# A change to a kernel

A Trainium2 kernel in raw Bass. Each change is traced through the code before it is run; then its result is given, and at the end why.

## The inputs

From the reference program:

~~~python
D_MODEL = 1024
BATCH = 1
SEQ = 512
DEPTH = 2
DEC_BATCH = 8
DEC_SEQ = 1
PAST_LEN = 4096
PAGE_SIZE = 128
N_META = 16
CHUNK = 128
RET_HEADS = 4
RET_DK = 256
RET_DV = 512
RET_QK = RET_HEADS * RET_DK
RET_V = RET_HEADS * RET_DV
ROPE_BASE = 10000.0
RW_HEADS = 16
RW_N = 64
RW_C = RW_HEADS * RW_N
LORA_W = 64
LORA_A = 64
LORA_V = 32
LORA_G = 128
RWKV_IN = 3 * RW_C + LORA_W + LORA_A + LORA_G
C_IN = 2 * RET_QK + 2 * RET_V + RWKV_IN + 2 * D_MODEL
D_FF = ((8 * D_MODEL + 3 * 256 - 1) // (3 * 256)) * 256
NORM_EPS = 1e-6
LNX_EPS = 64e-5
kernel_name = 'retnet_rwkv7_parallel_hybrid_step'
_drawn_inputs = setup_inputs
def setup_inputs(seed: int = 0) -> dict:
    key = jax.random.key(seed)
    ks = jax.random.split(key, 32)
    f32 = jnp.float32
    def nrm(k, shape, scale):
        return jax.random.normal(k, shape, f32) * scale
    return {
        'x_prompt': nrm(ks[0], (BATCH, SEQ, D_MODEL), 1.0),
        'x_sample': nrm(ks[1], (DEC_BATCH, DEC_SEQ, D_MODEL), 1.0),
        'state_ret': nrm(ks[2], (DEPTH, DEC_BATCH, RET_HEADS, RET_DK, RET_DV), 0.3),
        'state_wkv': nrm(ks[3], (DEPTH, DEC_BATCH, RW_HEADS, RW_N, RW_N), 0.5),
        'state_shift': nrm(ks[4], (DEPTH, DEC_BATCH, RWKV_IN), 1.0),
        'meta_tokens': nrm(ks[5], (N_META, D_MODEL), 1.0),
        'norm_gain': 1.0 + nrm(ks[6], (DEPTH, 4, D_MODEL), 0.05),
        'w_in': nrm(ks[7], (DEPTH, D_MODEL, C_IN), D_MODEL ** -0.5),
        'w_ret_out': nrm(ks[8], (DEPTH, RET_V, D_MODEL), RET_V ** -0.5),
        'w_rwkv_out': nrm(ks[9], (DEPTH, RW_C, D_MODEL), RW_C ** -0.5),
        'w_out': nrm(ks[10], (DEPTH, D_MODEL, D_MODEL), D_MODEL ** -0.5),
        'rwkv_mu': jax.random.uniform(ks[11], (DEPTH, RWKV_IN), f32),
        'rwkv_w0': -2.0 + nrm(ks[12], (DEPTH, RW_C), 1.0),
        'rwkv_w2': nrm(ks[13], (DEPTH, LORA_W, RW_C), 0.5 * LORA_W ** -0.5),
        'rwkv_a0': nrm(ks[14], (DEPTH, RW_C), 0.1),
        'rwkv_a2': nrm(ks[15], (DEPTH, LORA_A, RW_C), 0.5 * LORA_A ** -0.5),
        'rwkv_g2': nrm(ks[16], (DEPTH, LORA_G, RW_C), LORA_G ** -0.5),
        'rwkv_kk': 0.85 + nrm(ks[17], (DEPTH, RW_C), 0.05),
        'rwkv_ka': 1.0 + nrm(ks[18], (DEPTH, RW_C), 0.05),
        'rwkv_rk': nrm(ks[19], (DEPTH, RW_C), 0.1),
        'rwkv_lnx_w': 1.0 + nrm(ks[20], (DEPTH, RW_C), 0.05),
        'rwkv_lnx_b': nrm(ks[21], (DEPTH, RW_C), 0.02),
        'rwkv_v0': 1.0 + nrm(ks[22], (DEPTH - 1, RW_C), 0.1),
        'rwkv_v1': nrm(ks[23], (DEPTH - 1, RW_C, LORA_V), RW_C ** -0.5),
        'rwkv_v2': nrm(ks[24], (DEPTH - 1, LORA_V, RW_C), 0.5 * LORA_V ** -0.5),
        'ffn_w1': nrm(ks[25], (DEPTH, D_MODEL, D_FF), D_MODEL ** -0.5),
        'ffn_w3': nrm(ks[26], (DEPTH, D_MODEL, D_FF), D_MODEL ** -0.5),
        'ffn_w2': nrm(ks[27], (DEPTH, D_FF, D_MODEL), D_FF ** -0.5),
    }
def setup_inputs(seed=0):
    import zlib
    import numpy as np
    out = dict(_drawn_inputs(seed))
    spreads = {}
    factors = {'rwkv_lnx_b': 3.514}
    for name, (base, spread) in spreads.items():
        noise = np.random.default_rng([zlib.crc32(name.encode()), seed]).standard_normal(out[name].shape)
        drawn = base * np.exp(spread * noise) if base else spread * noise
        out[name] = jnp.asarray(drawn.astype(out[name].dtype))
    for name, factor in factors.items():
        out[name] = (out[name] * factor).astype(out[name].dtype)
    return out
~~~

## The kernel

This version passes the check below. Parts that the changes do not touch are left out, as marked.

~~~python
import math
import numpy as np
import concourse.bass as bass
from concourse import mybir
F32 = mybir.dt.float32
F32R = mybir.dt.float32r
ALU = mybir.AluOpType
ACT = mybir.ActivationFunctionType
P = 128
DEPTH, D_MODEL, SEQ, N_META, NB = 2, 1024, 512, 16, 8
KT = D_MODEL // P
TP = SEQ + N_META
T = TP + NB
HALF = T // 2
NC = 5
L = 2 * math.ceil(TP / NC / 2)
CH = [(c * L, min(L, TP - c * L)) for c in range(NC)]
HB = TP // 2
RH, DK, DV = 4, 256, 512
WH, WN = 16, 64
# ... lines 21 to 27 left out
TAB = {}
# ... lines 29 to 33 left out
    TAB[_n] = (_at, _w)
    _at += _w
NTAB = _at
# ... lines 37 to 85 left out
class Count:
    def __init__(self, known):
        self.known = known
        self.per = dict(known.get("per", {}))
        self.now, self.sems, self.new = {}, {}, {}
    def add(self, name, event, by=1):
        self.now[name] = self.now.get(name, 0) + by
        assert event not in self.new, event
        self.new[event] = (name, self.now[name])
        return self.sems[name], by
    def after(self, *event):
        name, value = self.known.get(event, (next(iter(self.sems)), 1))
        return self.sems[name], value
# ... lines 99 to 102 left out
def program(nc, d, known):
    C = Count(known)
# ... lines 105 to 114 left out
        C.sems[n] = nc.alloc_semaphore(n)
# ... lines 116 to 137 left out
    arena = sb("arena", 6 * KT * T)
# ... lines 139 to 142 left out
    tab = sb("tab", NTAB)
    par = sb("par", NPAR)
    lora = sb("lora", 4 * 1024 + KT * 32)
    low = sb("low", 2 * T)
    gd = sb("gd", T)
    rows = sb("rows", 3 * KT * NC + KT * NB)
    ps = nc.alloc_psum_tensor("ps", [P, 8, 512], F32)[:]
    def tb(name, rows_=P):
        a, w = TAB[name]
        return tab[0:rows_, a:a + w]
# ... lines 153 to 190 left out
    r_, k_, v_, w_, a_, kk_ = six
    tmp = [cut(yy, i * 540, 540) for i in range(7)]
# ... lines 193 to 195 left out
    mats = {}
    for n in ("X", "D", "AT", "DT", "Gak", "Grb", "Grk"):
        mats[n] = cut(xx, at, 8, L, rows_=L); at += 8 * L
# ... lines 199 to 225 left out
    def slot(name):
        return slots.get(name, 0)
# ... lines 228 to 232 left out
    def tensor_engine(pe):
        with pe.Fori(0, DEPTH) as l:
            state = {"tile": 0, "use": 0}
            order = []
            def take(name):
                n = state["use"]
                state["use"] += 1
                order.append(name)
                new_slots[name] = n % 4
                if n >= 4:
                    pe.wait_ge(*C.after("free", order[n - 4]))
                return n % 4
            def mm(phase, ins, *event):
                ins.then_inc(*C.add(f"pe_{phase}", event))
                C.new["tiles before", event] = state["tile"]
            def dense(phase, name, rhs, kt, ready=None):
                s = take(name)
                high, low_ = rhs
                for i in range(kt):
# ... lines 252 to 256 left out
                    if t % GROUP == 0:
                        pe.wait_ge(*C.after("w low", g))
# ... lines 259 to 268 left out
                    C.new["tiles before", ("mm", name)] = state["tile"]
# ... lines 270 to 292 left out
            for h in range(RH):
# ... lines 294 to 296 left out
                for c2 in range((NC + 1) // 2):
                    s = take(("vt", h, c2))
                    for c in range(min(2, NC - 2 * c2)):
                        c0, n = CH[2 * c2 + c]
# ... lines 301 to 304 left out
                for c4 in range(2):
                    s = take(("kt", h, c4))
                    for c in range(4 * c4, min(4 * c4 + 4, NC)):
                        for i in range(2):
                            a = (c % 2) * DK + i * P
                            c0, n = CH[c]
# ... lines 311 to 335 left out
                def query(b):
                    s = new_slots["so", h, b]
                    pe.wait_ge(*C.after("state", h, b))
                    for i in range(4):
                        for j in range(2):
                            ins = pe.matmul(ps[:, 2 * s, i:i + 1], st[b % 4][:, j, i * P:(i + 1) * P],
                                            q[:, j, TP + b:TP + b + 1], start=(j == 0), stop=(j == 1))
                    mm("ret", ins, "sample out", h, b)
# ... lines 344 to 350 left out
                for i in range(4):
                    s = take(("pv", h, i))
                    for j in range(NC):
                        if i == 0:
                            pe.wait_ge(*C.after("scores", h, j))
                        for half in range(2):
# ... lines 357 to 359 left out
                            n = CH[j][1]
# ... lines 361 to 363 left out
                    mm("ret", ins, "mm", ("pv", h, i))
# ... lines 365 to 367 left out
                s = take(("st", h))
                pe.wait_ge(*C.after("k rows", h))
                for i in range(2):
                    for c in range(NC):
                        n = CH[c][1]
                        ins = pe.matmul(ps[:, 2 * s + i, :], k_tok[0:n, c, i * P:(i + 1) * P], v_tok[0:n, c, :],
                                        start=(c == 0), stop=(c == NC - 1))
                mm("ret", ins, "mm", ("st", h))
                pe.wait_ge(*C.after("o square sum", h, 3))
                small("ret", ("on", h), [tb("mean_v")], [o_sq[:, 0, :]])
            for b in range(KT // 2):
                dense("mix", ("gw", b), xp, KT)
            for b in range(KT):
                dense("mix", ("gr", b), xp, KT)
                dense("mix", ("ro", b), split_o, 16, (lambda i: ("o low", i)) if b == 0 else None)
            for b in range(KT // 2, KT):
                dense("mix", ("gw", b), xp, KT)
            for b in range(2):
                dense("wkv", ("rw", 24 + b), xp, KT)
            for b in range(KT):
                dense("wkv", ("rw", 16 + b), xp, KT)
            pe.wait_ge(*C.after("lora in"))
            dense("wkv", ("rw", 8), xp, KT)
            pe.wait_ge(*C.after("shifted", 23))
            v1 = cut(lora, 4096, KT, 32)
            small("wkv", "v1", [v1[:, i, :] for i in range(KT)], [v_[:, i, :] for i in range(KT)], 32)
            def rest(b):
                dense("wkv", ("rw", b), xp, KT)
                if b == 0:
# ... lines 397 to 415 stand in the diff
                    pe.wait_ge(*C.after("s kk", b))
                    mm("scan", pe.matmul(ps[:, 2 * s, :], tb("blk"), cut(yy, 2 * W1, W1), start=True, stop=True),
                       "mm", ("sk", b))
                if x_ == 3:
                    s = take(("sv", b))
                    pe.wait_ge(*C.after("v diag", b))
                    mm("scan", pe.matmul(ps[:, 2 * s, :], tb("blk"), cut(yy, 3 * W1, W1), start=True, stop=True),
                       "mm", ("sv", b))
                if x_ == 5:
                    s = take(("sy", b))
                    pe.wait_ge(*C.after("ws new", b))
                    for hp in range(KT):
                        for e in range(2):
                            lo = slice(e * WN, (e + 1) * WN)
# ... lines 430 to 456 stand in the diff
                            i = 4 * half + j
                            ins = pe.matmul(ps[0:n, 2 * s, j * n:(j + 1) * n], mats[lhs][0:n, i, 0:n],
                                            mats[rhs][0:n, i, 0:n], start=True, stop=True)
                        mm("scan", ins, "mm", (name, u, half))
                    def turned(lv, half):
                        pe.wait_ge(*C.after("DT", u, half, lv))
                        s = take((f"D{lv}", u, half))
                        for j in range(4):
                            ins = pe.transpose(ps[0:n, 2 * s, j * n:(j + 1) * n], mats["DT"][0:n, 4 * half + j, 0:n],
# ... lines 466 to 475 stand in the diff
                        fill.pop(0)()
                        turned(lv, 1)
                        for half in range(2):
                            pe.wait_ge(*C.after("D", u, half, lv))
                            four(f"X{lv}", "AT", "D", half)
                        for half in range(2):
                            pe.wait_ge(*C.after("X", u, half, lv))
                            four(f"T{lv}", "X", "DT", half)
                        if 2 * c + o < NB:
                            sample_step(x_, 2 * c + o)
                    s = take(("C", u))
                    pe.wait_ge(*C.after("s mid", u))
                    for j in range(4):
                        pe.matmul(ps[0:n, 2 * s, j * P:(j + 1) * P], kk_[:, 4 * o + j, cs],
                                  s_mid[:, j].rearrange("p a b -> p (a b)"), start=True, stop=False)
                        for e in range(2):
                            hs = slice(e * WN, (e + 1) * WN)
                            ins = pe.matmul(ps[0:n, 2 * s, j * P + e * WN:j * P + (e + 1) * WN],
                                            mats["Gak"][0:n, 4 * e + j, 0:n], toks["Vt"][0:n, j, hs],
                                            start=False, stop=(e == 1))
                    mm("scan", ins, "mm", ("C", u))
                    sy = take(("Y", u))
                    for j in range(4):
                        pe.matmul(ps[:, 2 * sy, j * n:(j + 1) * n], s_mid[:, j].rearrange("p a b -> p (a b)"),
                                  r_[:, 4 * o + j, cs], start=(j == 0), stop=False, skip_group_check=True)
                    def add_y(lhs, m, last):
                        for j in range(4):
                            for e in range(2):
                                hs = slice(e * WN, (e + 1) * WN)
                                ins = pe.matmul(ps[hs, 2 * sy, j * n:(j + 1) * n], lhs(j, e, hs),
                                                mats[m][0:n, 4 * e + j, 0:n], start=False,
                                                stop=(last and j == 3), skip_group_check=True)
                        return ins
                    add_y(lambda j, e, hs: toks["Vt"][0:n, j, hs], "Grk", False)
                    pe.wait_ge(*C.after("C done", u))
                    pe.wait_ge(*C.after("DT", u, 1, 128))
                    s = take(("U", u))
                    for j in range(4):
                        for e in range(2):
                            i = 2 * j + e
                            ins = pe.matmul(ps[0:n, 2 * s, i * WN:(i + 1) * WN], mats["DT"][0:n, 4 * e + j, 0:n],
                                            c_tok[0:n, i, :], start=True, stop=True)
                    mm("scan", ins, "mm", ("U", u))
                    pe.wait_ge(*C.after("U done", u))
                    s = take(("S", u))
                    for j in range(4):
                        dst = ps[:, 2 * s, j * P:(j + 1) * P]
                        pe.matmul(dst, toks["Kt"][0:n, j, :], toks["Vt"][0:n, j, :], start=True, stop=False)
# ... lines 524 to 529 stand in the diff
            pe.wait_ge(*C.after("sy done", NB - 1))
            pe.wait_ge(*C.after("g low"))
            for b in range(-2, KT):
                if b + 2 < KT:
                    small("out", ("mu", b + 2), [tb("blk")], [r_[:, b + 2, :]])
                if 0 <= b + 1 < KT:
                    pe.wait_ge(*C.after("yc squared", b + 1))
                    small("out", ("va", b + 1), [tb("blk")], [k_[:, b + 1, :]])
                if b >= 0:
                    small("out", ("gg", b), [lora[:, 2048 + b * P:2048 + (b + 1) * P]], [low[:, T:2 * T]])
            for b in range(KT):
                dense("out", ("wo", b), split_r, KT, (lambda i: ("r low", i)) if b == 0 else None)
            for b in range(KT):
                dense("out", ("mo", b), split_y, KT, (lambda i: ("y low", i)) if b == 0 else None)
# ... lines 544 to 548 left out
            for b in range(KT):
                dense("ffn", ("f2", b), split_h, FK, (lambda i: ("hidden low", i)) if b == 0 else None)
# ... lines 551 to 553 left out
    def scalar_engine(act):
        with act.Fori(0, DEPTH) as l:
            def do(phase, ins, *event):
                ins.then_inc(*C.add(f"act_{phase}", event))
                act.wait_ge(*C.last(f"act_{phase}"))
            groups = {"next": 0}
            def split_weights(name):
                until = min(known.get(("tiles before", ("mm", name)), 0) // GROUP + 3, NGROUPS)
                for g in range(groups["next"], until):
                    n = g * GROUP // LOAD
                    if g * GROUP % LOAD == 0:
                        act.wait_ge(C.sems[f"w_full{n % 2}"], 16 * (n // 2 + 1))
                    if g >= 3:
                        act.wait_ge(*C.after("w used", g - 3))
                    a = g * GROUP % LOAD * P
                    act.activation(w_parts[:, g % 3, 0, :], ring[:, n % 2, a:a + GROUP * P], ACT.Copy).then_inc(
                        *C.add("act_split", ("w high", g)))
                    groups["next"] = g + 1
            def got(name):
                split_weights(name)
                act.wait_ge(*C.after("mm", name))
            def square(n, src, i):
                do("norm", act.activation(sq_at[n][:, i, :], src[:, i, :], ACT.Square), "squared", n, i)
            def high(phase, dst, src, *event):
                do(phase, act.activation(dst, src, ACT.Copy), *event)
# ... lines 579 to 582 left out
            def rsqrt(phase, buf, name, eps, scale=1.0):
                got(name)
                e = TAB["eps"][0] + eps
                do(phase, act.activation(wide(buf), bank2(name), ACT.Ln, bias=tab[:, e:e + 1], scale=scale), "free", name)
                do(phase, act.activation(buf, buf, ACT.Exp, scale=-0.5), "rsqrt", name)
# ... lines 588 to 592 left out
            for h in range(RH):
                for i in range(4):
                    got((f"v{i}", h))
                    if i == 0 and h:
                        act.wait_ge(*C.after("mm", ("on", h - 1)))
# ... lines 598 to 613 left out
                for c4 in range(2):
# ... lines 615 to 617 left out
                    for c in cl:
# ... lines 619 to 621 left out
                        do("ret", act.activation(k_tok[0:n, c, :], ps[0:n, 2 * s + (c % 4) // 2, a:a + DK], ACT.Copy,
                                                 scale=tab[0:n, kd:kd + 1]), "k row", h, c)
# ... lines 624 to 633 left out
                def sample_out(b):
                    act.wait_ge(*C.after("sample out", h, b))
# ... lines 636 to 669 left out
            for b in range(KT):
# ... lines 671 to 674 left out
                split_weights(("ro", b))
# ... lines 676 to 680 left out
            do("wkv", act.activation(tmp[0][:, 0:1], tab[:, TAB["id"][0]:TAB["id"][0] + 1], ACT.Copy, scale=0.0), "z0")
            do("wkv", act.activation(tmp[1][:, 0:1], tab[:, TAB["id"][0]:TAB["id"][0] + 1], ACT.Copy, scale=0.0), "z1")
            seen = []
            def raw(i):
# ... lines 685 to 689 left out
                do("wkv", act.activation(wide(tmp[n % 2][:, 1:T + 1]), bank2(("rw", i)), ACT.Copy), "free", ("rw", i))
                do("wkv", act.activation(sh_new[:, i, :], tmp[n % 2][:, TP:T + 1], ACT.Copy), "shift kept", i)
# ... lines 692 to 694 left out
            do("wkv", act.activation(low[0:64, 0:T], low[0:64, 0:T], ACT.Tanh), "tanh")
# ... lines 696 to 699 left out
            act.wait_ge(*C.after("low zero"))
            do("wkv", act.activation(wide(low[0:32, T:2 * T]), bank2("v1", 32), ACT.Copy), "v low")
            C.new["free", "v1"] = C.new["v low",]
            for b in range(KT):
                if b:
                    raw(8 + b)
                raw(b)
                got(("w", b))
                do("wkv", act.activation(wide(w_[:, b, :]), bank2(("w", b)), ACT.Sigmoid, bias=pr("w0", b)),
                   "free", ("w", b))
                got(("a", b))
                do("wkv", act.activation(wide(a_[:, b, :]), bank2(("a", b)), ACT.Sigmoid, bias=pr("a0", b)),
                   "free", ("a", b))
                got(("vm", b))
                if b:
                    act.wait_ge(*C.after("kk", b - 1))
                do("wkv", act.activation(wide(tmp[3][:, 0:T]), bank2(("vm", b)), ACT.Sigmoid, bias=pr("v0", b)),
                   "free", ("vm", b))
                if b == KT - 1:
# ... lines 719 to 735 stand in the diff
                    def token_rows(tok):
                        got((tok, u))
                        s = slot((tok, u))
                        do("scan", act.activation(toks[tok][0:n].rearrange("p a b -> p (a b)"), ps[0:n, 2 * s, :], ACT.Copy),
                           "free", (tok, u))
                    if u == (0, 0):
                        act.wait_ge(*C.after("scaled", KT - 1))
                    token_rows("Vt")
                    for lv in LEVELS:
                        for half in range(2):
                            name = (f"D{lv}", u, half)
                            got(name)
                            s = slot(name)
                            do("scan", act.activation(mats["D"][0:n, 4 * half:4 * half + 4, 0:n],
                                                      ps[0:n, 2 * s, 0:4 * n].rearrange("p (a b) -> p a b", b=n), ACT.Copy),
                               "D", u, half, lv)
                            C.new["free", name] = C.new["D", u, half, lv]
# ... lines 753 to 757 left out
                    s = slot(("C", u))
                    do("scan", act.activation(c_tok[0:n].rearrange("p a b -> p (a b)"), ps[0:n, 2 * s, :], ACT.Copy),
                       "C done", u)
                    C.new["free", ("C", u)] = C.new["C done", u]
                    got(("U", u))
                    s = slot(("U", u))
                    do("scan", act.activation(u_tok[0:n].rearrange("p a b -> p (a b)"), ps[0:n, 2 * s, :], ACT.Copy),
                       "U done", u)
                    C.new["free", ("U", u)] = C.new["U done", u]
                    got(("Y", u))
                    s = slot(("Y", u))
                    do("scan", act.activation(r_[:, 4 * o:4 * o + 4, c0:c0 + n],
                                              ps[:, 2 * s, 0:4 * n].rearrange("p (a b) -> p a b", b=n), ACT.Copy),
                       "Y done", u)
                    C.new["free", ("Y", u)] = C.new["Y done", u]
            def yc_square(b):
                act.wait_ge(*C.after("yc", b))
                do("out", act.activation(k_[:, b, :], r_[:, b, :], ACT.Square), "yc squared", b)
# ... lines 776 to 778 left out
            for b in range(-2, KT):
                if b + 2 < KT:
                    yc_square(b + 2)
                if 0 <= b + 1 < KT:
                    rsqrt("out", k_[:, b + 1, :], ("va", b + 1), 1, 1.0 / WN)
# ... lines 784 to 786 left out
            for b in range(KT):
                split_weights(("wo", b))
# ... lines 789 to 803 left out
            for b in range(FK):
# ... lines 805 to 808 left out
                if b >= 3:
                    act.wait_ge(*C.after("hidden low", b - 3))
# ... lines 811 to 820 left out
    def vector_engine(vec):
        with vec.Fori(0, DEPTH) as l:
            def do(phase, ins, *event):
                ins.then_inc(*C.add(f"vec_{phase}", event))
                vec.wait_ge(*C.last(f"vec_{phase}"))
            def got(name):
                vec.wait_ge(*C.after("mm", name))
            def mul(phase, out, a, b, *event):
                do(phase, vec.tensor_tensor(out, a, b, ALU.mult), *event)
# ... lines 830 to 837 left out
            def norm_add(n, src, gain):
                vec.wait_ge(*C.after("rsqrt", (n,)))
# ... lines 840 to 843 left out
            def norm_split(n, gain):
# ... lines 845 to 849 left out
                vec.wait_ge(*C.after("rsqrt", (n,)))
# ... lines 851 to 865 left out
            for h in range(RH):
# ... lines 867 to 927 left out
                vec.wait_ge(*C.after("rsqrt", ("on", h)))
# ... lines 929 to 932 left out
            for i in range(16):
                vec.wait_ge(*C.after("o high", i))
                low_part("mix", split_o, i, o_all[:, i, :], "o low", i)
# ... lines 936 to 938 left out
            for b in range(KT):
                vec.wait_ge(*C.after("free", ("gr", b)))
                got(("ro", b))
                mul("mix", wide(y[:, b, :]), bank2(("ro", b)), wide([rope_a, rope_b][b % 2]), "free", ("ro", b))
            seen = []
            vec.wait_ge(*C.after("shift in"))
            def shift(i, dst):
# ... lines 946 to 948 left out
                rw = tmp[n % 2]
                do("wkv", vec.tensor_tensor(tmp[2][:, 0:TP], rw[:, 0:TP], rw[:, 1:TP + 1], ALU.subtract), "diff", i)
                do("wkv", vec.tensor_tensor(tmp[2][:, TP:T], sh_in[:, i, :], rw[:, TP + 1:T + 1], ALU.subtract), "diff s", i)
                do("wkv", vec.scalar_tensor_tensor(dst, tmp[2][:, 0:T], pr("mu", i), rw[:, 1:T + 1], ALU.mult, ALU.add),
                   "shifted", i)
            shift(24, low[:, 0:T])
# ... lines 955 to 957 left out
            EM = math.exp(-0.5)
            for b in range(KT):
                shift(8 + b, k_[:, b, :])
                shift(b, r_[:, b, :])
                vec.wait_ge(*C.after("free", ("w", b)))
                do("wkv", vec.tensor_scalar(tmp[2][:, 0:T], w_[:, b, :], -EM, None, ALU.mult), "log decay", b)
                do("wkv", vec.tensor_tensor_scan(tmp[6][:, 0:NC * L], tb("keep"), tmp[2][:, 0:NC * L], 0.0, ALU.mult, ALU.add),
                   "summed", b)
                cum = tmp[6][:, 0:NC * L].rearrange("p (c t) -> p c t", t=L)
                r0 = b * 3 * NC
                do("wkv", vec.tensor_copy(rows[:, r0:r0 + NC], cum[:, :, L // 2]), "mid", b)
                do("wkv", vec.tensor_copy(rows[:, 3 * KT * NC + b * NB:3 * KT * NC + (b + 1) * NB], tmp[2][:, TP:T]),
                   "sample decay", b)
                do("wkv", vec.tensor_tensor(cum, cum, bc(rows[:, r0:r0 + NC], L), ALU.subtract), "from mid", b)
                do("wkv", vec.tensor_copy(rows[:, r0 + NC:r0 + 2 * NC], cum[:, :, L - 1]), "ends", b)
                do("wkv", vec.tensor_copy(rows[:, r0 + 2 * NC - 1:r0 + 2 * NC], tmp[6][:, TP - 1:TP]), "end", b)
                do("wkv", vec.tensor_tensor(w_[:, b, 0:TP], tmp[6][:, 0:TP], tmp[2][:, 0:TP], ALU.subtract), "e", b)
# ... lines 975 to 977 left out
                do("wkv", vec.tensor_tensor(tmp[4][:, 0:T], kk_[:, b, :], v_[:, b, :], ALU.subtract), "vf - v", b)
                mul("wkv", tmp[4][:, 0:T], tmp[4][:, 0:T], tmp[3][:, 0:T], "vf part", b)
                do("wkv", vec.tensor_tensor(v_[:, b, :], v_[:, b, :], tmp[4][:, 0:T], ALU.add), "v mixed", b)
                do("wkv", vec.tensor_scalar(kk_[:, b, :], k_[:, b, :], pr("kkw", b), None, ALU.mult), "kk raw", b)
                vec.wait_ge(*C.after("free", ("a", b)))
                do("wkv", vec.tensor_scalar(tmp[2][:, 0:T], a_[:, b, :], -1.0, pr("ka", b), ALU.add, ALU.mult), "a ka", b)
                do("wkv", vec.scalar_tensor_tensor(k_[:, b, :], tmp[2][:, 0:T], 1.0, k_[:, b, :], ALU.add, ALU.mult),
                   "k'", b)
                do("wkv", vec.scalar_tensor_tensor(tmp[4][:, 0:T], r_[:, b, :], pr("rk", b), k_[:, b, :], ALU.mult,
                                                   ALU.mult), "rkk", b)
                got(("kn", b))
                do("wkv", vec.tensor_scalar(wide(tmp[3][:, 0:T]), bank2(("kn", b)), 1e-24, None, ALU.max), "floor", b)
                C.new["free", ("kn", b)] = C.new["floor", b]
# ... lines 991 to 1000 stand in the diff
                mul("wkv", wide(w_[:, b, :]), bank2(("bo", b)), wide(v_[:, b, :]), "scaled", b)
                C.new["free", ("bo", b)] = C.new["scaled", b]
            def sample_step(x_, b):
                col = lambda src: bc(src[:, :, TP + b], WN)
                if x_ == 2:
                    got(("sk", b))
                    mul("scan", wt[2], ps[:, 2 * slot(("sk", b)), :].rearrange("p (a b) -> p a b", b=WN), col(a_),
                        "free", ("sk", b))
                if x_ == 3:
                    got(("sv", b))
                    mul("scan", wt[3], ps[:, 2 * slot(("sv", b)), :].rearrange("p (a b) -> p a b", b=WN), col(k_),
                        "free", ("sv", b))
                if x_ == 5:
                    got(("sy", b))
                    for e in range(2):
                        lo = slice(e * WN, (e + 1) * WN)
                        do("scan", vec.tensor_copy(r_[lo, :, TP + b], ps[lo, 2 * slot(("sy", b)) + e, 0:KT]),
                           "sy done" if e else "sy half done", b)
                    C.new["free", ("sy", b)] = C.new["sy done", b]
            do("scan", vec.memset(s_wkv, 0.0), "s zero")
            do("scan", vec.memset(s_mid, 0.0), "s mid zero")
            rr = rows[:, 0:3 * KT * NC].rearrange("p (k n c) -> p k n c", n=3, c=NC)
            for c, (c0, n) in enumerate(CH):
# ... lines 1024 to 1029 stand in the diff
                        got(("Y", (0, 0)))
                    for e in range(2):
# ... lines 1032 to 1063 stand in the diff
                            C.new["free", (f"X{lv}", u, half)] = C.new["X", u, half, lv]
                        for half in range(2):
                            got((f"T{lv}", u, half))
                            do("scan", vec.tensor_tensor(m4("DT", half), m4("DT", half), b4(f"T{lv}", half), ALU.add),
                               "DT", u, half, 2 * lv)
                            C.new["free", (f"T{lv}", u, half)] = C.new["DT", u, half, 2 * lv]
                        if 2 * c + o < NB:
                            sample_step(x_, 2 * c + o)
                    got(("S", u))
                    s = slot(("S", u))
                    for e in range(2):
                        hs = slice(e * WN, (e + 1) * WN)
                        add = ps[hs, 2 * s, :].rearrange("p (a e b) -> p a e b", e=2, b=WN)[:, :, e, :]
                        do("scan", vec.tensor_tensor(s_wkv[hs, own, :], s_mid[hs, :, e, :], add, ALU.add), "s sum", u, e)
                    C.new["free", ("S", u)] = C.new["s sum", u, 1]
                    mul("scan", s_wkv[:, own, :], s_wkv[:, own, :], bc(rr[:, own, 1, c], WN), "s new", u)
            def centre(b):
                got(("mu", b))
                do("out", vec.scalar_tensor_tensor(wide(r_[:, b, :]), bank2(("mu", b)), -1.0 / WN, wide(r_[:, b, :]),
                                                   ALU.mult, ALU.add), "yc", b)
                C.new["free", ("mu", b)] = C.new["yc", b]
            def low_r(b):
                vec.wait_ge(*C.after("r high", b))
                low_part("out", split_r, b, r_[:, b, :], "r low", b)
            def low_y(b):
                vec.wait_ge(*C.after("y high", b))
                low_part("out", split_y, b, y[:, b, :], "y low", b)
            centre(0)
            centre(1)
            for b in range(KT):
                if b + 2 < KT:
                    centre(b + 2)
                vec.wait_ge(*C.after("rsqrt", ("va", b)))
                mul("out", r_[:, b, :], r_[:, b, :], k_[:, b, :], "yn", b)
                do("out", vec.tensor_scalar(r_[:, b, :], r_[:, b, :], pr("lnw", b), pr("lnb", b), ALU.mult, ALU.add), "ya", b)
                do("out", vec.tensor_tensor(r_[:, b, :], r_[:, b, :], w_[:, b, :], ALU.add), "yb", b)
                got(("gg", b))
                mul("out", wide(r_[:, b, :]), bank2(("gg", b)), wide(r_[:, b, :]), "y gated", b)
                C.new["free", ("gg", b)] = C.new["y gated", b]
# ... lines 1103 to 1107 left out
            for b in range(KT):
                got(("wo", b))
                mul("out", wide(gate_b[:, b, :]), bank2(("wo", b)), wide(gate_b[:, b, :]), "free", ("wo", b))
                do("out", vec.tensor_tensor(y[:, b, :], y[:, b, :], gate_b[:, b, :], ALU.add), "mixed in", b)
# ... lines 1112 to 1118 left out
            def low_h(b):
                vec.wait_ge(*C.after("hidden high", b))
                low_part("ffn", split_h, b, gtmp[b % 3], "hidden low", b)
# ... lines 1122 to 1135 left out
    def bcm(ap, n):
        return ap.unsqueeze(1).broadcast_to([ap.shape[0], n, ap.shape[1]])
    def sync_engine(sp):
        sp.dma_start(xx[:, 0:KT * T], d["x"]).then_inc(x_in, 16)
        sp.dma_start(tab, d["tab"]).then_inc(table_in, 16)
        with sp.Fori(0, DEPTH) as l:
            def dma(name, out, in_, *event):
                sp.dma_start(out, in_).then_inc(*C.add(name, event, 16))
# ... lines 1144 to 1152 left out
            for h in range(RH):
# ... lines 1154 to 1157 left out
                for b in range(NB):
# ... lines 1159 to 1161 left out
                    if b >= 1:
                        hb = h * NB + b + 3
                        if hb < RH * NB:
                            sp.wait_ge(*C.after("rst out", h, b - 1))
                            sp.wait_ge(*C.after("sample out", h, b - 1))
# ... lines 1167 to 1169 left out
                if (h + 1) * NB + 3 < RH * NB:
                    sp.wait_ge(*C.after("rst out", h, NB - 1))
                    sp.wait_ge(*C.after("sample out", h, NB - 1))
# ... lines 1173 to 1190 left out
            sp.wait_ge(*C.after("scaled", KT - 1))
# ... lines 1192 to 1195 left out
            for b in range(NB):
                sp.wait_ge(*C.after("ws new", b))
                dma(f"ws_out{b % 2}", d["nwkv_s"][bass.ds(l, 1), b].rearrange("a p k v -> p (a k) v"), ws[b % 2], "ws out", b)
                if b + 2 < NB:
                    sp.wait_ge(*C.after("ws out", b))
                    sp.wait_ge(*C.after("mm", ("sy", b)))
# ... lines 1202 to 1204 left out
            sp.wait_ge(*C.after("mm", ("sy", NB - 1)))
            sp.wait_ge(*C.after("sh out"))
            dma("y_back", yy, d["y_park"], "y back")
            sp.wait_ge(*C.after("s new", (NC - 1, 1)))
            dma("wp_out", d["nwkv_p"][bass.ds(l, 1)].rearrange("a p k v -> p (a k) v"), s_wkv, "wp out")
            sp.wait_ge(*C.after("wp out"))
            sp.wait_ge(*C.after("mm", ("Y", (NC - 1, 1))))
# ... lines 1212 to 1219 left out
    def pool_engine(pool):
        with pool.Fori(0, DEPTH) as l:
            def load(n):
                if n >= 2:
                    pool.wait_ge(*C.after("w low", (n - 1) * LOAD // GROUP - 1))
                pool.dma_start(ring[:, n % 2], d["w"][bass.ds(l * NLOADS + n, 1)].rearrange("a p n -> p (a n)")).then_inc(
                    C.sems[f"w_full{n % 2}"], 16)
            def sample(b):
                s_ = ws[b % 2]
                col = lambda src: bc(src[:, :, TP + b], WN)
                wrow = rows[:, 3 * KT * NC:].rearrange("p (k b) -> p k b", b=NB)[:, :, b]
                def do(out, a_op, b_op, op, *event):
                    pool.tensor_tensor(out, a_op, b_op, op).then_inc(*C.add("pool_scan", event))
                    pool.wait_ge(*C.last("pool_scan"))
                pool.wait_ge(*C.after("ws in", b))
                do(wt[0], s_, col(kk_), ALU.mult, "s kk", b)
                do(wt[1], bcm(tb("id2"), KT), col(v_), ALU.mult, "v diag", b)
                do(s_, s_, bc(wrow, WN), ALU.mult, "s w", b)
                pool.wait_ge(*C.after("free", ("sk", b)))
                do(s_, s_, wt[2], ALU.subtract, "s - skk b", b)
                pool.wait_ge(*C.after("free", ("sv", b)))
                do(s_, s_, wt[3], ALU.add, "ws new", b)
            after_scan = stream_order().index(("w_rwkv_out", 0, 0)) // GROUP
            load(0)
            for g in range(NGROUPS):
                n = g * GROUP // LOAD
                if g * GROUP % LOAD == 0 and n + 1 < NLOADS:
                    load(n + 1)
                if g == after_scan:
                    pool.wait_ge(*C.after("scaled", KT - 1))
                    for b in range(NB):
                        sample(b)
                a = g * GROUP % LOAD * P
                pool.wait_ge(*C.after("w high", g))
                pool.tensor_tensor(w_parts[:, g % 3, 1, :], ring[:, n % 2, a:a + GROUP * P], w_parts[:, g % 3, 0, :].bitcast(F32),
                                   ALU.subtract).then_inc(*C.add("pool_split", ("w low", g)))
            pool.wait_ge(arrived, len(go))
            nums = sorted(z.num for z in of_layer)
            assert nums == list(range(nums[0], nums[-1] + 1))
            pool.dma_reset(range(nums[0], nums[-1] + 1))
            pool.sem_clear(range(nums[0], nums[-1] + 1))
            for z in go.values():
                pool.sem_inc(z, 1)
    block = nc.Block()
    with block as bk:
        bk.tensor(tensor_engine)
        bk.scalar(scalar_engine)
        bk.vector(vector_engine)
        bk.gpsimd(pool_engine)
        bk.sync(sync_engine)
    return {**C.result(), "slots": new_slots}
def tables():
    t = np.zeros((P, NTAB), np.float32)
    def put(name, a):
        o, w = TAB[name]
        t[:a.shape[0], o:o + w] = a
    i = np.arange(P)
    same = (i[:, None] // WN == i[None, :] // WN)
# ... lines 1278 to 1280 left out
    put("id", np.eye(P))
    put("id2", np.concatenate([np.eye(WN)] * 2))
    put("row8", (i[:, None] % 32 == np.arange(NB)[None, :]) * 1.0)
    a, b = np.arange(L)[:, None], np.arange(L)[None, :]
    put("strict_st", (a < b) * 1.0)
    put("incl_st", (a <= b) * 1.0)
# ... lines 1287 to 1289 left out
    put("one_st", level(1).T)
# ... lines 1291 to 1293 left out
    pos = np.concatenate([np.arange(TP), np.full(NB, 4096)]).astype(np.float32)
# ... lines 1295 to 1300 left out
    put("kdec", (g[None, :, None] ** (TP - 1 - np.arange(NC)[None, None, :] * L - m)).reshape(L, RH * NC))
    rel = np.arange(TP)[None, None, :] - np.arange(L)[None, :, None]
    dec = np.where(rel >= 0, g[:, None, None] ** np.maximum(rel, 0), 0.0).astype(np.float32)
    return t, dec
def kernel(**inputs):
    import concourse.bacc as bacc
    from concourse.bass_utils import run_bass_kernel_spmd
    I = {n: np.asarray(a) for n, a in inputs.items()}
# ... lines 1309 to 1338 left out
    tab, dec = tables()
# ... lines 1340 to 1355 left out
    got = {n: np.asarray(r[f"out_{n}"]) for n in outs}
# ... lines 1357 to 1365 left out
~~~

## The check

Each version is built for the chip and then run in the instruction-level simulator with its race detector on. The run must end, and the outputs must be finite and agree with the reference within bounds. A version can fail by a data race, a semaphore race, a deadlock, NaN or inf, wrong values, a read of memory that it has not written, or a refusal by the build. The simulator fills memory that was never written with NaN and refuses most reads of bytes that still belong to an earlier tile. The race detector takes semaphore waits and drains, with what follows from them, as order. Queue order serves between TensorE's matmuls and transposes, except in the row-tile case below; on another engine it does not order a compute instruction's write after an earlier compute instruction's read, whatever the distance. It also counts as data races, when nothing orders them, two engines on one PSUM bank and 32-partition quadrant, reads included; two matmuls from different row tiles of one tiling mode into one bank and quadrant; and two Pool instructions in which different Q7 cores both read or both write the same 16 partitions, the cores being counted from each operand's start partition. A wait on an engine's compute instruction covers its earlier compute instructions. Most reads of SBUF or PSUM bytes last written under another tensor's name are refused, padding included.

## Change 1, to the kernel above

~~~diff
--- before.py
+++ after.py
@@ -397,19 +397,22 @@
                     pe.wait_ge(*C.after("tanh"))
                 small("wkv", ("w", b), [lora[:, b * P:(b + 1) * P]], [low[:, 0:T]])
                 small("wkv", ("a", b), [lora[:, 1024 + b * P:1024 + (b + 1) * P]], [low[:, 0:T]])
-                if b == 0:
-                    pe.wait_ge(*C.after("v low"))
+            def v_gate(b):
                 small("wkv", ("vm", b), [lora[:, 3072 + b * P:3072 + (b + 1) * P]], [low[:, T:2 * T]])
             rest(0)
+            pe.wait_ge(*C.after("v low"))
+            v_gate(0)
             for b in range(KT):
                 if b + 1 < KT:
                     dense("wkv", ("rw", 9 + b), xp, KT)
                 pe.wait_ge(*C.after("kk squared", b))
                 small("wkv", ("kn", b), [tb("blk")], [tmp[3][:, 0:T]])
+                if b + 1 < KT:
+                    rest(b + 1)
                 pe.wait_ge(*C.after("rkk", b))
                 small("wkv", ("bo", b), [tb("blk")], [tmp[4][:, 0:T]])
                 if b + 1 < KT:
-                    rest(b + 1)
+                    v_gate(b + 1)
             def sample_step(x_, b):
                 if x_ == 2:
                     s = take(("sk", b))
@@ -430,27 +433,29 @@
                             ins = pe.matmul(ps[lo, 2 * s + e, hp:hp + 1], ws[b % 2][lo, hp, :],
                                             r_[lo, hp, TP + b:TP + b + 1], start=True, stop=True)
                     mm("scan", ins, "mm", ("sy", b))
+            def grams(u, name, src, half, pairs):
+                (c0, n), o = CH[u[0]], u[1]
+                cs, hs = slice(c0, c0 + n), slice(half * WN, (half + 1) * WN)
+                s = take((name, u, half, pairs[0]))
+                rk = arena[hs, 0:6 * KT * T].rearrange("p (a k t) -> p a k t", a=6, t=T)
+                for m, j in enumerate(pairs):
+                    ins = pe.matmul(ps[0:n, 2 * s + m // 2, (m % 2) * 2 * n:(m % 2 + 1) * 2 * n],
+                                    src[hs, 4 * o + j, cs], rk[:, 0:6:5, 4 * o + j, cs], start=True, stop=True)
+                mm("scan", ins, "mm", (name, u, half, pairs[0]))
+            def first_grams(u):
+                if u[0] == 0:
+                    pe.wait_ge(*C.after("scaled", 4 * u[1] + 3))
+                grams(u, "B", a_, 0, (0, 1, 2, 3))
+            first_grams((0, 0))
             for c, (c0, n) in enumerate(CH):
                 cs = slice(c0, c0 + n)
                 for o in range(2):
                     u = (c, o)
-                    if c == 0:
-                        pe.wait_ge(*C.after("scaled", 4 * o + 3))
-                    def head(i):
-                        return slice((i // 4) * WN, (i // 4 + 1) * WN)
                     def token_rows(src, tok):
                         s = take((tok, u))
                         for j in range(4):
                             ins = pe.transpose(ps[0:n, 2 * s, j * P:(j + 1) * P], src[:, 4 * o + j, cs], tb("id"))
                         mm("scan", ins, "mm", (tok, u))
-                    def grams(name, src, half, pairs):
-                        s = take((name, u, half, pairs[0]))
-                        for m, j in enumerate(pairs):
-                            rk = arena[head(4 * half), 0:6 * KT * T].rearrange("p (a k t) -> p a k t", a=6, t=T)
-                            ins = pe.matmul(ps[0:n, 2 * s + m // 2, (m % 2) * 2 * n:(m % 2 + 1) * 2 * n],
-                                            src[head(4 * half), 4 * o + j, cs], rk[:, 0:6:5, 4 * o + j, cs],
-                                            start=True, stop=True)
-                        mm("scan", ins, "mm", (name, u, half, pairs[0]))
                     def four(name, lhs, rhs, half):
                         s = take((name, u, half))
                         for j in range(4):
@@ -466,10 +471,9 @@
                                                tab[0:n, TAB["id"][0]:TAB["id"][0] + n])
                         mm("scan", ins, "mm", (f"D{lv}", u, half))
                     token_rows(v_, "Vt")
-                    grams("B", a_, 0, (0, 1, 2, 3))
-                    grams("B", a_, 1, (0, 1, 2, 3))
-                    fill = [lambda: grams("K", k_, 0, (0, 1)), lambda: grams("K", k_, 0, (2, 3)),
-                            lambda: grams("K", k_, 1, (0, 1)), lambda: grams("K", k_, 1, (2, 3)),
+                    grams(u, "B", a_, 1, (0, 1, 2, 3))
+                    fill = [lambda: grams(u, "K", k_, 0, (0, 1)), lambda: grams(u, "K", k_, 0, (2, 3)),
+                            lambda: grams(u, "K", k_, 1, (0, 1)), lambda: grams(u, "K", k_, 1, (2, 3)),
                             lambda: token_rows(a_, "Bt"), lambda: token_rows(k_, "Kt")]
                     for x_, lv in enumerate(LEVELS):
                         turned(lv, 0)
@@ -524,6 +528,8 @@
                         ins = pe.matmul(dst, toks["Bt"][0:n, j, :],
                                         u_tok[0:n, 2 * j:2 * j + 2, :].rearrange("p a b -> p (a b)"), start=False, stop=True)
                     mm("scan", ins, "mm", ("S", u))
+                    if u != (NC - 1, 1):
+                        first_grams((c, 1) if o == 0 else (c + 1, 0))
                     ins = add_y(lambda j, e, hs: u_tok[0:n, 2 * j + e, :], "Grb", True)
                     mm("scan", ins, "mm", ("Y", u))
             pe.wait_ge(*C.after("Y done", (NC - 1, 1)))
@@ -719,17 +725,17 @@
                     do("wkv", act.activation(low[:, T:2 * T], gd, ACT.Sigmoid), "g low")
                 act.wait_ge(*C.after("kk raw", b))
                 do("wkv", act.activation(tmp[3][:, 0:T], kk_[:, b, :], ACT.Square), "kk squared", b)
+                split_weights(("kn", b))
+                act.wait_ge(*C.after("floor", b))
+                do("wkv", act.activation(tmp[3][:, 0:T], tmp[3][:, 0:T], ACT.Ln), "log of kk", b)
+                do("wkv", act.activation(tmp[3][:, 0:T], tmp[3][:, 0:T], ACT.Exp, scale=-0.5), "rsqrt", ("kn", b))
+                do("wkv", act.activation(w_[:, b, 0:TP], w_[:, b, 0:TP], ACT.Exp), "exp e'", b)
                 do("wkv", act.activation(tmp[5][:, 0:TP], tmp[6][:, 0:TP], ACT.Exp), "exp e", b)
                 do("wkv", act.activation(tmp[6][:, 0:TP], tmp[6][:, 0:TP], ACT.Exp, scale=-1.0), "exp -e", b)
-                do("wkv", act.activation(w_[:, b, 0:TP], w_[:, b, 0:TP], ACT.Exp), "exp e'", b)
                 rw = rows[:, b * 3 * NC:b * 3 * NC + 2 * NC]
                 do("wkv", act.activation(rw, rw, ACT.Exp), "rows", b)
                 wr = rows[:, 3 * KT * NC + b * NB:3 * KT * NC + (b + 1) * NB]
                 do("wkv", act.activation(wr, wr, ACT.Exp), "sample rows", b)
-                split_weights(("kn", b))
-                act.wait_ge(*C.after("floor", b))
-                do("wkv", act.activation(tmp[3][:, 0:T], tmp[3][:, 0:T], ACT.Ln), "log of kk", b)
-                do("wkv", act.activation(tmp[3][:, 0:T], tmp[3][:, 0:T], ACT.Exp, scale=-0.5), "rsqrt", ("kn", b))
             for c, (c0, n) in enumerate(CH):
                 for o in range(2):
                     u = (c, o)
@@ -991,10 +997,12 @@
                 vec.wait_ge(*C.after("rsqrt", ("kn", b)))
                 mul("wkv", kk_[:, b, :], kk_[:, b, :], tmp[3][:, 0:T], "kk", b)
                 mul("wkv", a_[:, b, :], a_[:, b, :], kk_[:, b, :], "b", b)
-                vec.wait_ge(*C.after("sample rows", b))
+                vec.wait_ge(*C.after("exp e'", b))
                 do("wkv", vec.scalar_tensor_tensor(kk_[:, b, 0:TP], kk_[:, b, 0:TP], -1.0, w_[:, b, 0:TP], ALU.mult,
                                                    ALU.mult), "kn", b)
+                vec.wait_ge(*C.after("exp e", b))
                 mul("wkv", r_[:, b, 0:TP], r_[:, b, 0:TP], tmp[5][:, 0:TP], "r scaled", b)
+                vec.wait_ge(*C.after("exp -e", b))
                 mul("wkv", k_[:, b, 0:TP], k_[:, b, 0:TP], tmp[6][:, 0:TP], "k scaled", b)
                 mul("wkv", a_[:, b, 0:TP], a_[:, b, 0:TP], tmp[6][:, 0:TP], "b scaled", b)
                 got(("bo", b))
@@ -1024,6 +1032,28 @@
                 for o in range(2):
                     u = (c, o)
                     own = slice(4 * o, 4 * o + 4)
+                    def m4(m, half):
+                        return mats[m][0:n, 4 * half:4 * half + 4, 0:n]
+                    def b4(name, half):
+                        return ps[0:n, 2 * slot((name, u, half)), 0:4 * n].rearrange("p (a b) -> p a b", b=n)
+                    def mask_(m, k=4):
+                        return bcm(tb(m, n)[:, 0:n], k)
+                    def gram_masks(name, half, pairs, m, which):
+                        key = (name, u, half, pairs[0])
+                        got(key)
+                        s = slot(key)
+                        for bk in range(len(pairs) // 2):
+                            src = ps[0:n, 2 * s + bk, 0:4 * n].rearrange("p (a t b) -> p a t b", a=2, t=2)[:, :, which, :]
+                            j = 4 * half + pairs[0] + 2 * bk
+                            do("scan", vec.tensor_tensor(mats[m][0:n, j:j + 2, 0:n], src,
+                                                         mask_(("incl_st", "strict_st")[which], 2), ALU.mult),
+                               m, u, half, pairs[0] + 2 * bk)
+                            C.new["free", key] = C.new[m, u, half, pairs[0] + 2 * bk]
+                    idl = bcm(tab[0:n, TAB["id"][0]:TAB["id"][0] + n], 4)
+                    for half in range(2):
+                        gram_masks("B", half, (0, 1, 2, 3), "AT", 1)
+                        mul("scan", m4("DT", half), m4("AT", half), mask_("one_st"), "DT1", u, half)
+                        do("scan", vec.tensor_tensor(m4("DT", half), m4("DT", half), idl, ALU.add), "DT", u, half, 2)
                     if c:
                         got(("Y", (c - 1, 1) if o == 0 else (c, 0)))
                     elif o:
@@ -1032,32 +1062,12 @@
                         hs = slice(e * WN, (e + 1) * WN)
                         mul("scan", s_mid[hs, :, e, :], s_wkv[hs, own, :], bc(rr[hs, own, 0, c], WN),
                             "s mid" if e else "s mid half", u)
-                    def m4(m, half):
-                        return mats[m][0:n, 4 * half:4 * half + 4, 0:n]
-                    def b4(name, half):
-                        return ps[0:n, 2 * slot((name, u, half)), 0:4 * n].rearrange("p (a b) -> p a b", b=n)
-                    def mask_(m, k=4):
-                        return bcm(tb(m, n)[:, 0:n], k)
-                    def gram_masks(name, half, pairs, first, second):
-                        key = (name, u, half, pairs[0])
-                        got(key)
-                        s = slot(key)
-                        banks = len(pairs) // 2
-                        for t, (m, w) in enumerate(((first, "incl_st"), (second, "strict_st"))):
-                            for bk in range(banks):
-                                src = ps[0:n, 2 * s + bk, 0:4 * n].rearrange("p (a t b) -> p a t b", a=2, t=2)[:, :, t, :]
-                                j = 4 * half + pairs[0] + 2 * bk
-                                do("scan", vec.tensor_tensor(mats[m][0:n, j:j + 2, 0:n], src, mask_(w, 2), ALU.mult),
-                                   m, u, half, pairs[0] + 2 * bk)
-                        C.new["free", key] = C.new[second, u, half, pairs[-2]]
-                    idl = bcm(tab[0:n, TAB["id"][0]:TAB["id"][0] + n], 4)
                     for half in range(2):
-                        gram_masks("B", half, (0, 1, 2, 3), "Grb", "AT")
-                        mul("scan", m4("DT", half), m4("AT", half), mask_("one_st"), "DT1", u, half)
-                        do("scan", vec.tensor_tensor(m4("DT", half), m4("DT", half), idl, ALU.add), "DT", u, half, 2)
+                        gram_masks("B", half, (0, 1, 2, 3), "Grb", 0)
                     for x_, lv in enumerate(LEVELS):
                         if x_ < 4:
-                            gram_masks("K", x_ // 2, ((0, 1), (2, 3))[x_ % 2], "Grk", "Gak")
+                            gram_masks("K", x_ // 2, ((0, 1), (2, 3))[x_ % 2], "Grk", 0)
+                            gram_masks("K", x_ // 2, ((0, 1), (2, 3))[x_ % 2], "Gak", 1)
                         for half in range(2):
                             got((f"X{lv}", u, half))
                             mul("scan", m4("X", half), b4(f"X{lv}", half), mask_(f"lv{lv}"), "X", u, half, lv)
~~~

### Trace

1. Hunks in order.
 - PE, wkv: `vm` leaves `rest`. `rest(b+1)` now precedes `bo b`, and `v_gate(b+1)` follows it. The `v low` wait is still before `vm 0`. PSUM slots shift.
 - PE, scan: `grams` is hoisted and `first_grams` issues B half 0 ahead, carrying the `scaled` wait. The old calls are replaced. The next unit's B half 0 goes after `S` and before the Grb part of Y.
 - ACT, wkv: Ln/Exp on `tmp[3]` move forward. The order is then `exp e'`, `exp e`, `exp -e`, `rows`, `sample rows`.
 - Vector, wkv: the `sample rows` wait becomes waits on `exp e'`, `exp e` and `exp -e`.
 - Vector, scan: the AT and DT masks move before the Y wait and `s mid`. Grb follows, and `gram_masks` handles one triangle per call.

2. Can the new wkv slot order deadlock? Takes from `rw 0` are rw0, w0, a0, vm0, rw9, kn0, rw1, w1, a1, bo0, vm1, rw10, kn1. Each waits for the entry four back: kn0 on w0, rw1 on a0, w1 on vm0, a1 on rw9, bo0 on kn0, vm1 on rw1. rw9 is freed by ACT's `raw(9)`, after ACT's wait on `floor 0`. That needs kn0, which PE issues before a1. bo0 needs kn0's free (`floor 0`) and `rkk 0`, both before vector's `got(bo 0)`. ACT's `got(vm 1)` follows raw(1), w1 and a1, all issued before bo0. A middle trip (b=3) has the same shape. The last is a7, bo6, vm7, kn7, bo7, so bo7 waits on a7, already consumed. Nothing in the printed lines closes a cycle; the waits inside `raw` are left out.

3. Do the weight splits keep up? ACT reaches `split_weights(("kn", b))` before waiting on `floor b`, and its bound counts every tile before kn b, rw(9+b) included. rw(b+1) is covered by `got` in `raw(b+1)`. The `w used` g-3 wait names groups fully used before kn b. This closes.

4. Are the temporaries safe? `tmp[3]`: ACT's vm sigmoid for b+1 waits for `kk b`, vector's last read. `tmp[4]`: PE's bo b reads it, and vector passes `got(bo b)` before the next `vf - v`. `tmp[5]`: `exp e` b+1 follows `floor b+1`, later on vector than `r scaled b`. `tmp[6]`: vector waits `exp -e b` before using or rewriting it. `w_` block b is read after `exp e'`. `low[:, T:2T]` is overwritten by `g low` after `got(vm 7)`. All ordered.

5. Can the scan hang? Takes around a boundary are C, Y, U, S, B0', Vt', B1', D'. B0' waits for C's free, Vt' for Y done, B1' for U done, D' for S. PE issues Y's last matmul before Vt', so ACT can free Y. Vector needs B1' before its Y wait, and PE reaches B1' without vector. K00 waits for B0's free, now the Grb mask, which needs Y and `s mid` only. For (0,0) there is no Y wait; the last unit (4,1) skips `first_grams`. No cycle.

6. Do the early masks overwrite anything in use? The vector writes AT and DT after `got` of B half 0. PE issued that after U and S of the previous unit, so the earlier DT and AT reads are over. Grb is written only after the Y wait, and `s_mid` also. B0' lies in C's slot while the Y group stays open in another slot, so its bits are untouched by a start in other banks; the Trainium skill's PSUM page confines a clearing to the bank written.

7. What did the removed `sample rows` wait cover? It covered two further ACT writes after the three exps: `act.activation(rw, rw, ACT.Exp), "rows"` and `act.activation(wr, wr, ACT.Exp), "sample rows"`. For b<7 the vector's later wait on `exp e'` of b+1 covers them, since it covers ACT's earlier instructions. For b=7 nothing on vector up to `scaled 7` does.
 Vector readers: `s mid` of (0,0) uses blocks 0..3, `rows` columns 0..59. Unit (0,1) uses block 7, columns 105..119, after `got(("Y", (0, 0)))`. PE had waited for `C done` (0,0), later than `rows 7` on ACT. The vector readers are safe.

8. Who else reads `rows`? Pool does: `wrow = rows[:, 3 * KT * NC:]...[:, :, b]`, used in `do(s_, s_, bc(wrow, WN), ALU.mult, "s w", b)`. For b=0 it reads columns 120+8k for k=0..7, so 176 is included. ACT's `sample rows 7` rewrites 176..183 in place.
 Waits before this read on Pool: `scaled` 7, then `ws in` 0, then Pool's own completions. Previously `scaled 7` implied `sample rows 7` through vector's wait. Now it implies only `exp -e 7`, which ACT issues two instructions earlier.

9. Is there another path? Pool also waited for `w high` up to group after_scan-1. ACT's `split_weights(("kn", 7))` runs to tiles//GROUP+3 with all rw tiles counted, so those groups are split before `rows 7`. They bring no order. `ws in 0` comes from sync, whose printed wait is again `scaled 7`; lines 1192 to 1195 are left out. PE's bo7, behind `scaled 7`, waits on `rkk 7` and a7, both earlier. The first ACT event after `sample rows 7` that reaches Pool in the printed code is through `free ("sk", 0)`, and Pool waits for that after `s w 0`. The read of column 176 is thus unordered against the ACT write.

10. Is it met whatever the timing? ACT would probably finish long before Pool's third operation, so values may come out right. The detector counts order from waits, and this pair has none. The 00-overview page of the Trainium skill likewise says engines run independently and synchronise only through semaphores.

11. Weighing: the slot order, weight splits, temporaries and early masks close on printed waits. The one fault is the ACT write of `sample rows` 7 against Pool's read in `s w` 0, lost with the narrowed wait. The forecast is a data race, unless an unseen line of the sync engine restores the order.

Verdict before the run: it fails with a data race (chance of passing: 8 in 100).

### Result

The version failed with a data race.

~~~text
RaceCondition: Single-core race (core 0)
READ(rows_63) without proper synchronization with prior op WRITE(rows_63) which is Activation instruction #566, but this READ is only synchronized with Activation instructions through #564.
Prior Instruction I-15681 : ACT Activation wait:S[act_wkv]>=144 out=[dt.float32@rows_63_set+176:[[184, 128], [1, 8]]] in=[dt.float32@rows_63_set+176:[[184, 128], [1, 8]], 0, 1, 0] func=ActivationFunctionType.Exp  update:S[act_wkv]++1
Current Instruction I-21732 :  PL TensorTensor wait:S[pool_scan]>=2 out=[dt.float32@yy_51_set:[[4288, 128], [1, 512]]] in=[dt.float32@yy_51_set:[[4288, 128], [1, 512]], dt.float32@rows_63_set+120:[[184, 128], [8, 8], [0, 64]]] op=AluOpType.mult  update:S[pool_scan]++1
~~~

## Trying a fix

Steps 8 and 9 found this. ACT #566 is `sample rows` 7, writing columns 176 to 183; Pool's `s w` 0 reads from 120 in steps of 8, ordered only through #564, `exp -e` 7. Pool alone reads these columns unordered, so Pool must wait for that event.

~~~diff
--- before.py
+++ after.py
@@ -1257,4 +1257,5 @@
                     load(n + 1)
                 if g == after_scan:
+                    pool.wait_ge(*C.after("sample rows", KT - 1))
                     pool.wait_ge(*C.after("scaled", KT - 1))
                     for b in range(NB):
~~~

The wait counts #566 and hence `rows` 7 and every earlier ACT write before `sample(0)`. ACT issues it before its scan work and needs nothing from Pool's samples, so no cycle appears. Its count, 145, seems to be the last on `act_wkv`, which leaves no later increment to race. The narrowed vector waits stay. The remaining risk is a second race in the hoisted grams or early masks, hidden behind this one. Chance of passing: 88 in 100.

The patched version passed the check.

The pass shows that the check finds no second race, which the forecast had left possible; the patched version was not run on a chip. That 145 is the last count on `act_wkv` rests partly on left-out lines, but the wait does not need it: `do` makes ACT wait for each counted instruction before the next, so a later increment would be ordered after those that the wait counts. The added wait cures the fault. It gives up only that Pool's samples could start before that ACT instruction ends. The narrowed vector waits, the hoisted grams and the early masks all stay.

## Why change 1 failed

The deciding rule is the check's: waits, with what follows from them, give order. Before the change the vector's `sample rows` wait stood ahead of `scaled`, so Pool inherited the ACT write through it. The 00-overview page calls unsynchronised access a real hazard, so a chip has the hazard too. A stale value there was not shown by a run, and the vector work between `exp -e` and `scaled` makes it improbable.

The trace in hindsight. The forecast was right. Step 8 decided it, with column 176, the read after `scaled` 7 and coverage ending "two instructions earlier". The message shows the column and the coverage, and the printed waits show the place of the read. Its `pool_scan` count on the reading instruction fits step 10's "third operation". Step 7 holds as well: the patched version leaves the vector's reads of `rows` without a new wait, and it passed.

Step 9 left open whether unseen sync lines restore the order; the message settles that they do not. Steps 2 and 3 lean on left-out lines for the waits inside `raw`.

To carry over. When a wait on an engine's event is narrowed to an earlier one, list every buffer that the instructions no longer covered read or write. Look for conflicting accesses, on the waiting engine and on engines that inherited the order through it, that no other wait orders. Check the last loop trip separately, since no following trip's wait covers it.
